# A change to a kernel

A Trainium2 kernel in Tile for eight cores. Each change is traced through the code before it is run; then its result is given, and at the end why.

## The inputs

From the reference program:

~~~python
D_MODEL = 1024
BATCH = 1
SEQ = 1024
DEPTH = 1
D_FF = 2816
RMS_EPS = 1e-6
SUBLN_EPS = 1e-5
CONV_WIDTH = 4
DN_HEADS = 8
DN_HEAD_DIM = 64
DN_WIDTH = DN_HEADS * DN_HEAD_DIM
DN_CHUNK = 64
DIFF_HEADS = 4
DIFF_HEAD_DIM = 64
DIFF_V_DIM = 2 * DIFF_HEAD_DIM
DIFF_QK_WIDTH = DIFF_HEADS * 2 * DIFF_HEAD_DIM
DIFF_V_WIDTH = DIFF_HEADS * DIFF_V_DIM
Q_BLOCK = 128
N_BRANCHES = 2
IN_SPLIT_SIZES = (3 * DN_WIDTH, DN_WIDTH, DN_HEADS, DN_HEADS, DIFF_QK_WIDTH, DIFF_QK_WIDTH, DIFF_V_WIDTH, N_BRANCHES * D_MODEL)
W_IN_COLS = sum(IN_SPLIT_SIZES)
kernel_name = "hybrid_gdn_diffattn_macaron"
~~~

## The kernel

This version passes the check below. Parts that the changes do not touch are left out, as marked.

~~~python
from contextlib import ExitStack, contextmanager
import concourse.bass as bass
from concourse import mybir
F32 = mybir.dt.float32
BF = mybir.dt.bfloat16
HF = mybir.dt.float16
HS = 2.0 ** -8
AF = mybir.ActivationFunctionType
OP = mybir.AluOpType
AX = mybir.AxisListType
P = 128
GROUPS = [list(range(8))]
EIGHT = ("core_a", "core_b", "hbm")
def input_shard_spec():
    return {
        "ffn1_w_gate": (None, None, EIGHT),
        "ffn1_w_up": (None, None, EIGHT),
        "ffn1_w_down": (None, EIGHT, None),
        "ffn2_w_gate": (None, None, EIGHT),
        "ffn2_w_up": (None, None, EIGHT),
        "ffn2_w_down": (None, EIGHT, None),
        "dn_a_log": (None, EIGHT),
        "dn_dt_bias": (None, EIGHT),
    }
def kernel(tc, ins, outs):
    nc = tc.nc
    out = outs[0]
    with ExitStack() as st:
        st.enter_context(nc.allow_low_precision(reason="fp16 activations"))
        _body(nc, tc, st, ins, out)
def _body(nc, tc, st, ins, out):
    pid = nc.partition_id()
    cst = st.enter_context(tc.sbuf_pool(name="cst", bufs=1))
    wk = st.enter_context(tc.sbuf_pool(name="wk", bufs=2))
    ps = st.enter_context(tc.psum_pool(name="ps", bufs=1))
    V, S, G, T = nc.vector, nc.scalar, nc.gpsimd, nc.tensor
    BANKS = {"f": 2, "g0": 2, "g1": 2, "t": 2}
    def pa(name="pa", dt=F32, tag="f"):
        return ps.tile([P, 512 if dt == F32 else 1024], dt, name=name, tag=tag, bufs=BANKS[tag])
    @contextmanager
    def after(*insts):
        with ExitStack() as es:
            for i in insts:
                if i is not None:
                    es.enter_context(tc.issue_after(i.ins))
            yield
    rs = [cst.tile([P, 1024], HF, name=f"rs{t}") for t in range(8)]
    hT = [cst.tile([P, 8, 8, 64], HF, name=f"hT{h}") for h in range(2)]
    ex = [cst.tile([P, 8, 192], HF, name=f"ex{h}") for h in range(2)]
    x = ins["x"]
    S.preload_act_table_set("natural_log_exp_and_others")
    x_sb = cst.tile([P, 8, 1024], BF, name="x_sb", tag="s1")
    wg1 = cst.tile([P, 8, 352], BF, name="wg1", tag="wg")
    wu1 = cst.tile([P, 8, 352], BF, name="wu1", tag="wu")
    wd1 = cst.tile([P, 3, 1024], BF, name="wd1", tag="wd")
    xo = cst.tile([P, 1024], BF, name="xo")
    g1r = cst.tile([8, P], BF, name="g1r")
    SYNC = mybir.DependencyInfo(mybir.DependencyClass.Sync, mybir.DependencyReason.DATA)
    ld_anchor = [None]
    def ld(dst, src):
        i = nc.sync.dma_start(out=dst, in_=src)
        if ld_anchor[0] is not None:
            tc.add_manual_dep(i.ins, ld_anchor[0].ins.name, SYNC, reason="bulk load out of the way of sends")
    def load_x(t):
        ld(x_sb[:, t, :], x[0, t * P:(t + 1) * P, :])
    def load_down(dst, w):
        ld(dst[:, 0:2, :], w[0, 0:256, :].rearrange("(f p) d -> p f d", p=P))
        ld(dst[0:96, 2, :], w[0, 256:352, :])
    def load_kt(dst, src):
        ld(dst, src.rearrange("(k p) c -> p k c", p=P))
    load_x(0)
# ... lines 72 to 79 left out
    ident = cst.tile([P, P], HF, name="ident")
# ... lines 81 to 83 left out
    ident_b = cst.tile([P, P], BF, name="ident_b")
    G.tensor_copy(ident_b[:], ident[:])
    nhalf = cst.tile([P, 12], F32, name="nhalf")
    G.memset(nhalf[:], -0.5)
    epst = cst.tile([P, 1], F32, name="epst")
    G.memset(epst[:], 1e-6)
    one1 = cst.tile([P, 1], F32, name="one1")
    G.memset(one1[:], 1.0)
    prow_t = cst.tile([26, P], BF, name="prow_t")
# ... lines 93 to 95 left out
    xnT = [xnp.tile([P, 8, 512], HF, name=f"xnT{h}") for h in range(2)]
    ss1 = cst.tile([P, 8], F32, name="ss1")
    rs1 = cst.tile([P, 8], F32, name="rs1")
    g1T = cst.tile([P, 8], F32, name="g1T")
# ... lines 100 to 103 left out
    def rows_rstd(t0):
        for t in (t0, t0 + 1):
            if t in (2, 3):
                jv = wk.tile([P, 1024], HF, name="jv", tag="hb", bufs=1)
                V.scalar_tensor_tensor(jv[:], x_sb[:, t, :], 1.0, x_sb[:, t, :], OP.mult, OP.mult, accum_out=ss1[:, t:t + 1])
            else:
                junk = wk.tile([P, 1024], HF, name="junk", tag="junk", bufs=1)
                S.activation(junk[:], x_sb[:, t, :], AF.Square, accum_out=ss1[:, t:t + 1])
        S.activation(ss1[:, t0:t0 + 2], ss1[:, t0:t0 + 2], AF.Ln, bias=epst[:], scale=1.0 / 1024)
        S.activation(rs1[:, t0:t0 + 2], ss1[:, t0:t0 + 2], AF.Exp, scale=-0.5)
    def x_to_T(t, tags):
        dg = wk.tile([P, P], HF, name="dg", tag="dg", bufs=3)
# ... lines 116 to 138 left out
    conv = ins["conv_qkv"][0]
# ... lines 140 to 145 left out
    alog = cst.tile([P, 1], BF, name="alog")
    dtb = cst.tile([P, 1], BF, name="dtb")
    ld(alog[:], ins["dn_a_log"][0].partition_broadcast(P))
    ld(dtb[:], ins["dn_dt_bias"][0].partition_broadcast(P))
    lamv = cst.tile([P, 4, 64], BF, name="lamv")
# ... lines 151 to 153 left out
    w1 = cst.tile([P, 8, 322], BF, name="w1")
    for j, off in enumerate([0, 512, 1024, 2064, 2576]):
        load_kt(w1[:, :, j * 64:(j + 1) * 64], w_in[:, bass.ds(pid * 64 + off, 64)])
    w2 = cst.tile([P, 8, 128], BF, name="w2", tag="w2")
    hp = pid // 2
    load_kt(w2[:, :, 0:128], w_in[:, bass.ds(hp * 128 + 3088, 128)])
    ab16 = cst.tile([P, 8, 16], BF, name="ab16")
# ... lines 161 to 165 left out
    ones_f = cst.tile([P, P], F32, name="ones_f")
    G.memset(ones_f[:], 1.0)
    U_f = cst.tile([P, P], F32, name="U_f")
    G.affine_select(out=U_f[:], in_=ones_f[:], compare_op=OP.is_ge, fill=0.0, base=0,
                    pattern=[[1, P]], channel_multiplier=-1)
    ident_f = cst.tile([P, P], F32, name="ident_f")
    G.tensor_copy(ident_f[:], ident[:])
    U_b = cst.tile([P, P], HF, name="U_b")
    G.tensor_copy(U_b[:], U_f[:])
    zer = wk.tile([P, P], BF, name="zer", tag="ub")
    G.memset(zer[:], 0.0)
    mqk = cst.tile([P, P], BF, name="mqk")
    G.affine_select(out=mqk[:], in_=zer[:], compare_op=OP.is_ge, fill=-1e30, base=0,
                    pattern=[[-1, P]], channel_multiplier=1)
    mkq = cst.tile([P, P], BF, name="mkq")
# ... lines 181 to 183 left out
    LM = cst.tile([P, 7, P], HF, name="LM")
    ub_prev = ident
    for li, b in enumerate(levels):
        nb = 2 * b
        ub = wk.tile([P, P], HF, name="ub", tag="ub")
# ... lines 189 to 198 left out
    bones = cst.tile([P, P], HF, name="bones")
# ... lines 200 to 202 left out
    selw = cst.tile([P, 240], HF, name="selw")
    G.memset(selw[:], 0.0)
    pos = cst.tile([P, 9], F32, name="pos")
    G.iota(pos[:, 0:1], [[0, 1]], base=0, channel_multiplier=1, allow_small_or_imprecise_dtypes=True)
    G.iota(pos[:, 1:9], [[128, 8]], base=0, channel_multiplier=0, allow_small_or_imprecise_dtypes=True)
    kx = cst.tile([P, 8, 68], HF, name="kx")
    qx = cst.tile([P, 8, 68], HF, name="qx")
# ... lines 210 to 213 left out
    slt = cst.tile([P, 8], F32, name="slt")
    for r in range(8):
        G.memset(slt[:, r:r + 1], 2.0 ** (-2.0 * (r // 2 + 1)))
    q_aug = [cst.tile([P, 512], HF, name=f"q_aug{h}") for h in range(2)]
    k_aug = [cst.tile([P, 512], HF, name=f"k_aug{h}") for h in range(2)]
    for h in range(2):
        G.memset(q_aug[h][64:66, :], 1.0)
    v_aug = [cst.tile([P, 4, 129], HF, name=f"v_aug{h}") for h in range(2)]
    for h in range(2):
        G.memset(v_aug[h][:, :, 128:129], 1.0)
    qkraw = cst.tile([P, 1027], HF, name="qkraw")
    vraw = cst.tile([64, 1027], HF, name="vraw")
    G.memset(qkraw[:, 0:3], 0.0)
    G.memset(vraw[:, 0:3], 0.0)
    prm = cst.tile([P, 26], F32, name="prm")
    gm32 = cst.tile([P, 16], F32, name="gm32")
    gna = cst.tile([P, 1], F32, name="gna")
    cdg = cst.tile([P, 2, 4, P], HF, name="cdg")
    nea = cst.tile([P, 1], F32, name="nea")
    nlam = cst.tile([P, 1], F32, name="nlam")
    lam_t = cst.tile([P, 2], F32, name="lam_t")
    lam_e = cst.tile([P, 3], F32, name="lam_e")
    def late_consts():
        V.tensor_reduce(selw[:, 112:128], ident[:].rearrange("p (r i) -> p i r", i=16), AX.X, OP.add)
        pprm = pa("pprm", BF)
        T.transpose(pprm[:, 0:26], prow_t[:], ident_b[0:26, 0:26])
        V.tensor_copy(prm[:], pprm[:, 0:26])
        V.tensor_scalar(gm32[:], prm[:, 0:16], 32.0, None, OP.mult)
        V.tensor_scalar(gna[:], prm[:, 24:25], 1.0 / 8, None, OP.mult)
        for tap in range(4):
            V.tensor_scalar(cdg[:, 0, tap, :], ident[:], prm[:, 16 + tap:17 + tap], None, OP.mult)
            V.tensor_scalar(cdg[0:64, 1, tap, 0:64], ident[0:64, 0:64], prm[0:64, 20 + tap:21 + tap], None, OP.mult)
        lj = wk.tile([P, 64], F32, name="lj", tag="ub")
        for j in range(2):
            V.scalar_tensor_tensor(lj[:], lamv[:, 2 * j, :], 1.0, lamv[:, 2 * j + 1, :], OP.mult, OP.mult,
                                   accum_out=lam_t[:, j:j + 1])
        slope = cst.tile([P, 1], F32, name="slope")
# ... lines 251 to 253 left out
        for h in range(2):
            ptk = pa("ptk", HF)
            for t in range(4):
                T.transpose(ptk[0:67, t * P:(t + 1) * P], kx[:, h * 4 + t, 0:67], ident[:])
            V.tensor_copy(k_aug[h][64:67, :], ptk[64:67, 0:512])
    def ffn_gu(f, rhs, wg, wu, hh):
        fs = 128 if f < 2 else 96
        pg, pu = pa("pg"), pa("pu")
        for k in range(8):
            T.matmul(pg[0:fs, :], lhsT=wg[:, k, f * P:f * P + fs], rhs=rhs(k), start=(k == 0), stop=(k == 7))
        for k in range(8):
            m = T.matmul(pu[0:fs, :], lhsT=wu[:, k, f * P:f * P + fs], rhs=rhs(k), start=(k == 0), stop=(k == 7))
        sg = wk.tile([P, 512], F32, name="sg", tag="sg")
        S.activation(sg[0:fs, :], pg[0:fs, :], AF.Silu)
        V.scalar_tensor_tensor(hh[0:fs, f, :], pu[0:fs, :], HS, sg[0:fs, :], OP.mult, OP.mult)
        return m
    def ffn_down(t, wd, hh, sem):
        tt = t % 4
        part = wk.tile([P, 1024], HF, name="part", tag="part", bufs=3)
        for c in range(2):
            pd = pa("pd")
            for f in range(3):
                fs = 128 if f < 2 else 96
                m = T.matmul(pd[:], lhsT=hh[0:fs, f, tt * P:(tt + 1) * P], rhs=wd[0:fs, f, c * 512:(c + 1) * 512],
                             start=(f == 0), stop=(f == 2))
            if c == 0:
                S.copy(part[:, 0:512], pd[:])
            else:
                V.tensor_copy(part[:, 512:1024], pd[:])
        inc = cc.remote_dma_broadcast_einops(rs[t][:], part[:], remote_sem=sem, rearrange="R (S i) d -> S (R i) d")
        cc.wait_inc(sem, inc, acquire=[rs[t][:]])
        return m
    def reduce_half(th, resid, xn, tag, tiles=None):
        tiles = tiles or [4 * th + tt for tt in range(4)]
        ss = wk.tile([P, 2], F32, name="ssn", tag="ssn")
# ... lines 289 to 294 left out
        jk = wk.tile([P, 1024], HF, name="junk", tag="junk", bufs=1)
# ... lines 296 to 301 left out
    def row_rstd(r, ss, on_act=False):
        rsd = wk.tile([P, 2], F32, name="rsd", tag="rsd")
        if on_act:
            V.tensor_scalar(rsd[r, 0:1], ss[r, 0:1], ss[r, 1:2], 1024e-6, OP.add, OP.add)
            S.activation(rsd[r, 1:2], rsd[r, 0:1], AF.Ln)
            S.activation(rsd[r, 1:2], rsd[r, 1:2], AF.Exp, scale=-0.5)
            return rsd
        G.tensor_scalar(rsd[r, 0:1], ss[r, 0:1], ss[r, 1:2], 1024e-6, OP.add, OP.add)
        G.tensor_tensor(rsd[r, 1:2], rsd[r, 0:1], nhalf[r, 0:1], OP.pow)
        return rsd
    def norm_T(th, xn, ss, goff, dst, tag, on_act=False):
        r = slice(th * 64, th * 64 + 64)
        rsd = row_rstd(r, ss, on_act)
        hb = wk.tile([P, 1024], HF, name="hb", tag="hb", bufs=1)
        V.tensor_scalar(hb[r, 0:512], xn[r, 0:512], rsd[r, 1:2], None, OP.mult)
        S.activation(hb[r, 512:1024], xn[r, 512:1024], AF.Copy, scale=rsd[r, 1:2])
        for h in range(2):
            pt = pa("ptn", HF, tag=tag)
            for k in range(4):
                m = T.transpose(pt[:, k * 64:(k + 1) * 64], hb[r, (4 * h + k) * P:(4 * h + k + 1) * P], ident[r, r])
            V.tensor_tensor(dst[:, 4 * h:4 * h + 4, :], pt[:, 0:256].rearrange("p (k c) -> p k c", k=4),
                            gm32[:, goff + 4 * h:goff + 4 * h + 4].unsqueeze(2).to_broadcast([P, 4, 64]), OP.mult)
    def gather(th, src, sem):
        inc = cc.remote_dma_broadcast_einops(hT[th][:], src, remote_sem=sem, repeat="R p k i -> S p R k i")
        cc.wait_inc(sem, inc, acquire=[hT[th][:]])
    x1 = cst.tile([P, 1024], F32, name="x1")
    ho = [cst.tile([P, 8, 64], HF, name=f"ho{h}") for h in range(2)]
    hoa = cst.tile([P, 8, P], HF, name="hoa", tag="x2")
    hv = [hT[h][:].rearrange("p r k (t i) -> p k t r i", i=16) for h in range(2)]
    gth = cst.tile([P, 2048], HF, name="gth")
    zs = cst.tile([P, 512], HF, name="zs")
    kqT = [cst.tile([64, 4, 2, P], HF, name=f"kqT{h}") for h in range(2)]
    ods = [cst.tile([P, 192], HF, name=f"od{t}") for t in range(8)]
    H = [{}, {}]
# ... lines 336 to 338 left out
    def sem():
        return next(sem_i)
    hhA = wk.tile([P, 3, 512], HF, name="hh", tag="hh")
# ... lines 342 to 349 left out
    hhB = wk.tile([P, 3, 512], HF, name="hh", tag="hh")
# ... lines 351 to 363 left out
    hd = st.enter_context(tc.sbuf_pool(name="hd", bufs=1))
    wg2 = cst.tile([P, 8, 352], BF, name="wg2", tag="wg")
    wu2 = cst.tile([P, 8, 352], BF, name="wu2", tag="wu")
    wd2 = cst.tile([P, 3, 1024], BF, name="wd2", tag="wd")
    wo = cst.tile([P, 8, 1024], BF, name="wo", tag="s1")
    def load_gw(c):
        w = cst.tile([P, 8, 512], BF, name=f"gw{c}", tag=f"gw{c % 2}")
        load_kt(w[:], w_in[:, gcols[c]:gcols[c] + 512])
        gw.append(w)
    def proj1(hf):
        c0 = hf * 512
        pA, pB = pa("pA"), pa("pB")
        for k in range(8):
            m = T.matmul(pA[:], lhsT=w1[:, k, 0:128], rhs=hv[hf][:, k], start=(k == 0), stop=(k == 7))
            if k == 0:
                H[hf]["pA"] = m
        for k in range(8):
            m = T.matmul(pB[:], lhsT=w1[:, k, 128:256], rhs=hv[hf][:, k], start=(k == 0), stop=(k == 7))
        S.copy(qkraw[:, 3 + c0:515 + c0], pA[:])
        V.tensor_copy(vraw[:, 3 + c0:515 + c0], pB[0:64, :])
        S.mul(q_aug[hf][0:64, :], pB[64:128, :], 0.125)
        return m
    def proj2(hf):
        pC, pD = pa("pC"), pa("pD")
        for k in range(8):
            T.matmul(pC[0:66, :], lhsT=w1[:, k, 256:322], rhs=hv[hf][:, k], start=(k == 0), stop=(k == 7))
        for k in range(8):
            m = T.matmul(pD[:], lhsT=w2[:, k, :], rhs=hv[hf][:, k], start=(k == 0), stop=(k == 7))
        H[hf]["pD"] = m
        abr = hd.tile([P, 512], F32, name="abr", tag="fa", bufs=3)
        S.copy(abr[64:66, :], pC[64:66, :])
        V.tensor_copy(k_aug[hf][0:64, :], pC[0:64, :])
        pab = pa("pab")
        for n in range(4):
            T.transpose(pab[:, 2 * n:2 * n + 2], abr[64:66, n * P:(n + 1) * P], ident_f[64:66, 64:66])
        yb_ = hd.tile([P, 2, 4], F32, name="yb_", bufs=2)
        V.tensor_copy(yb_[:], pab[:, 0:8].rearrange("p (n a) -> p a n", a=2))
        V.tensor_scalar(yb_[:, 0, :], yb_[:, 0, :], dtb[:], None, OP.add)
        ny = hd.tile([P, 2, 4], F32, name="ny", bufs=2)
        V.scalar_tensor_tensor(ny[:, 0, :], yb_[:, 0, :], -1.0, yb_[:, 0, :], OP.mult, OP.min)
        V.tensor_scalar(ny[:, 1, :], yb_[:, 1, :], -1.0, 80.0, OP.mult, OP.min)
        H[hf].update(yb=yb_, ny=ny)
        vdT = hd.tile([P, 512], HF, name="vdT", tag="mA", bufs=2)
        S.copy(vdT[:], pD[:])
        ptv = pa("ptv", HF)
        for n in range(4):
            T.transpose(ptv[:, n * P:(n + 1) * P], vdT[:, n * P:(n + 1) * P], ident[:])
        V.tensor_copy(v_aug[hf][:, :, 0:128], ptv[:, 0:512].rearrange("p (n c) -> p n c", n=4))
    def conv(hf):
        c0 = hf * 512
        pq, pv = pa("pq", tag=f"g{hf}"), pa("pv", tag=f"g{hf}")
        for tap in range(4):
            T.matmul(pq[:], lhsT=cdg[:, 0, tap, :], rhs=qkraw[:, c0 + tap:c0 + tap + 512], start=(tap == 0), stop=(tap == 3))
        for tap in range(4):
            T.matmul(pv[0:64, :], lhsT=cdg[0:64, 1, tap, 0:64], rhs=vraw[:, c0 + tap:c0 + tap + 512],
                     start=(tap == 0), stop=(tap == 3))
        qks = hd.tile([P, 512], HF, name="qks", tag="qks", bufs=1)
        vs = hd.tile([64, 512], HF, name="vs", tag="vs", bufs=1)
        a1 = S.activation(qks[:], pq[:], AF.Silu)
        a2 = S.activation(vs[:], pv[0:64, :], AF.Silu)
        with after(a1, a2):
            les = S.preload_act_table_set("natural_log_exp_and_others")
        H[hf].update(qks=qks, vs=vs, les=les)
    def gdn_pre(hf):
        with after(H[hf]["les"]):
            if hf == 0:
                S.activation(lam_e[:, 2:3], alog[:], AF.Exp)
                V.tensor_scalar(nea[:], lam_e[:, 2:3], -1.0, None, OP.mult)
            gdn_pre2(hf, H[hf]["qks"], H[hf]["vs"])
            if hf == 0:
                S.activation(lam_e[:, 0:2], lam_t[:], AF.Exp)
                V.tensor_tensor(nlam[:], lam_e[:, 1:2], lam_e[:, 0:1], OP.subtract)
                V.tensor_scalar(nlam[:], nlam[:], -0.2, None, OP.add)
    def gdn_pre2(hf, qks, vs):
        h = H[hf]
        yb_ = h["yb"]
        sqk = hd.tile([P, 512], HF, name="sqk", tag="ha", bufs=2)
        V.tensor_tensor(sqk[:], qks[:], qks[:], OP.mult)
        pn = pa("pn", tag=f"g{hf}")
        T.matmul(pn[:], lhsT=bones[:], rhs=sqk[:], start=True, stop=True)
        rq = hd.tile([P, 512], F32, name="rq", tag="fa", bufs=3)
        S.activation(rq[:], pn[:], AF.Ln, bias=epst[:])
        S.activation(rq[:], rq[:], AF.Exp, scale=-0.5)
        kq = kqT[hf]
        V.tensor_tensor(kq[:, :, 0, :], qks[64:128, :].rearrange("p (n c) -> p n c", n=4),
                        rq[64:128, :].rearrange("p (n c) -> p n c", n=4), OP.mult)
        V.scalar_tensor_tensor(kq[:, :, 1, :], qks[0:64, :].rearrange("p (n c) -> p n c", n=4), 0.125,
                               rq[0:64, :].rearrange("p (n c) -> p n c", n=4), OP.mult, OP.mult)
        ny = h["ny"]
        S.activation(ny[:], ny[:], AF.Exp)
        beta = hd.tile([P, 4], F32, name="beta", bufs=2)
        V.tensor_scalar(beta[:], ny[:, 1, :], 1.0, None, OP.add)
        S.activation(ny[:, 0, :], ny[:, 0, :], AF.Ln, bias=one1[:])
        gg = hd.tile([P, 4], F32, name="gg", bufs=2)
        V.scalar_tensor_tensor(gg[:], yb_[:, 0, :], 0.0, ny[:, 0, :], OP.max, OP.add)
        V.tensor_scalar(gg[:], gg[:], nea[:], None, OP.mult)
        V.reciprocal(beta[:], beta[:])
        h["pgcm"] = None
        pgc = pa("pgc", tag=f"g{hf}")
        h["pgcm"] = T.matmul(pgc[:, 0:4], lhsT=U_f[:], rhs=gg[:], start=True, stop=True)
        T.matmul(pgc[:, 4:8], lhsT=ones_f[:], rhs=gg[:], start=True, stop=True)
        gcs = hd.tile([P, 3, 4], F32, name="gcs", bufs=2)
        V.tensor_copy(gcs[:, 0:3:2, :], pgc[:, 0:8].rearrange("p (a b) -> p a b", a=2))
        V.tensor_tensor(gcs[:, 1, :], gcs[:, 2, :], gcs[:, 0, :], OP.subtract)
        egs = hd.tile([P, 3, 4], F32, name="egs", bufs=2)
        S.activation(egs[:], gcs[:], AF.Exp)
        gU = hd.tile([P, 4, P], F32, name="gU", tag="fa", bufs=3)
        for n in range(4):
# ... lines 472 to 474 left out
        rel = hd.tile([P, 4, P], F32, name="rel", tag="fa", bufs=3)
        for n in range(4):
            V.tensor_scalar(rel[:, n, :], prow[:, n * P:(n + 1) * P], gcs[:, 0, n:n + 1], 0.0, OP.subtract, OP.min)
        dm = hd.tile([P, 4, P], HF, name="dm", bufs=2)
        S.activation(dm[:], rel[:], AF.Exp)
        egr = hd.tile([64, 4, P], HF, name="egr", tag="ha", bufs=2)
        S.activation(egr[:].rearrange("p n c -> p (n c)"), prow[0:64, :], AF.Exp)
        V.tensor_tensor(dm[:], dm[:], U_b[:].unsqueeze(1).to_broadcast([P, 4, P]), OP.mult)
        qdec = hd.tile([64, 4, P], HF, name="qdec", bufs=2)
        V.tensor_tensor(qdec[:], kq[:, :, 1, :], egr[:], OP.mult)
        ptkv = pa("ptkv", HF, tag=f"g{hf}")
        for n in range(4):
            T.transpose(ptkv[:, n * P:n * P + 64], kq[:, n, 0, :], ident[0:64, 0:64])
            T.transpose(ptkv[:, n * P + 64:(n + 1) * P], vs[:, n * P:(n + 1) * P], ident[0:64, 0:64])
        pkv = ptkv[:, 0:512].rearrange("p (n c) -> p n c", n=4)
        rhsw = hd.tile([P, 4, P], HF, name="rhsw", bufs=2)
        r192 = hd.tile([P, 4, 192], HF, name="r192", bufs=2)
        V.tensor_tensor(rhsw[:, :, 0:64], pkv[:, :, 0:64], egs[:, 0, :].unsqueeze(2).to_broadcast([P, 4, 64]), OP.mult)
        S.copy(rhsw[:, :, 64:128], pkv[:, :, 64:128])
        V.tensor_tensor(r192[:, :, 0:64], pkv[:, :, 0:64], egs[:, 1, :].unsqueeze(2).to_broadcast([P, 4, 64]), OP.mult)
        Bm = hd.tile([P, 4, P], HF, name="Bm", bufs=2)
        for n2 in range(2):
            pk = pa("pk", tag=f"g{hf}")
            for n in range(2 * n2, 2 * n2 + 2):
                o = (n % 2) * 256
                T.matmul(pk[:, o:o + 256], lhsT=kq[:, n, 0, :], rhs=kq[:, n, :, :].rearrange("p a c -> p (a c)"),
                         start=True, stop=True)
                V.scalar_tensor_tensor(Bm[:, n, :], pk[:, o:o + 128], beta[:, n:n + 1], dm[:, n, :], OP.mult, OP.mult)
            V.tensor_tensor(r192[:, 2 * n2:2 * n2 + 2, 64:192], pk[:].rearrange("p (n c) -> p n c", n=2)[:, :, 128:256],
                            dm[:, 2 * n2:2 * n2 + 2, :], OP.mult)
        h.update(beta=beta, egs=egs, qdec=qdec, rhsw=rhsw, r192=r192, Bm=Bm)
    def gdn_levels(hf, g_anchor=None):
        h = H[hf]
        Bm = h["Bm"]
        X = hd.tile([P, 4, P], HF, name="X", bufs=3)
        Y = hd.tile([P, 4, P], HF, name="Y", bufs=3)
        identb = ident[:].unsqueeze(1).to_broadcast([P, 4, P])
        for li, b in enumerate(levels):
            BL = hd.tile([P, 4, P], HF, name="BL", tag="BL", bufs=3)
            E = V if li == 0 else G
            E.tensor_tensor(BL[:], Bm[:], LM[:, li, :].unsqueeze(1).to_broadcast([P, 4, P]), OP.mult)
            if b == 1:
                py = pa("py", tag=f"g{hf}")
                for n in range(4):
                    sl = py[:, n * P:(n + 1) * P]
                    T.matmul(sl, lhsT=BL[:, n, :], rhs=ident[:], start=True, stop=False)
                    T.matmul(sl, lhsT=ident[:], rhs=ident[:], start=False, stop=True)
                S.copy(Y[:].rearrange("p n c -> p (n c)"), py[:])
                V.tensor_tensor(X[:], identb, BL[:], OP.add)
                yield
                continue
            pq_ = pa("pq_", tag=f"g{hf}")
            for n in range(4):
                T.matmul(pq_[:, n * P:(n + 1) * P], lhsT=BL[:, n, :], rhs=Y[:, n, :], start=True, stop=True)
            Q = hd.tile([P, 4, P], HF, name="Q", bufs=2)
            S.copy(Q[:].rearrange("p n c -> p (n c)"), pq_[:])
            if b < 64:
                py = pa("py", tag=f"g{hf}")
                for n in range(4):
                    sl = py[:, n * P:(n + 1) * P]
                    T.matmul(sl, lhsT=X[:, n, :], rhs=Q[:, n, :], start=True, stop=True)
                Y2 = hd.tile([P, 4, P], HF, name="Y", bufs=3)
                V.tensor_tensor(Y2[:], Y[:], py[:].rearrange("p (n c) -> p n c", n=4), OP.add)
            px = pa("px", tag=f"g{hf}")
            for n in range(4):
                sl = px[:, n * P:(n + 1) * P]
                T.matmul(sl, lhsT=ident[:], rhs=X[:, n, :], start=True, stop=False)
                m = T.matmul(sl, lhsT=Q[:, n, :], rhs=X[:, n, :], start=False, stop=True)
            X2 = hd.tile([P, 4, P], HF, name="X", bufs=3)
            h[f"xc{li}"] = S.copy(X2[:].rearrange("p n c -> p (n c)"), px[:])
            X, Y = X2, Y2
            h[f"lev{li}"] = m
            h["X"] = X
            yield
    def gdn_out(hf):
        h = H[hf]
        beta, egs, qdec, rhsw, r192, X = (h[k] for k in ("beta", "egs", "qdec", "rhsw", "r192", "X"))
        pw = pa("pw", tag=f"g{hf}")
        for n in range(4):
            T.matmul(pw[:, n * P:(n + 1) * P], lhsT=X[:, n, :], rhs=rhsw[:, n, :], start=True, stop=True)
        wu = hd.tile([P, 4, P], HF, name="wu", bufs=2)
        V.tensor_tensor(wu[:], pw[:].rearrange("p (n c) -> p n c", n=4), beta[:].unsqueeze(2).to_broadcast([P, 4, P]), OP.mult)
        AnT = hd.tile([64, 4, 64], HF, name="AnT", bufs=2)
        Qe = hd.tile([64, 4, P], HF, name="Qe", bufs=2)
        Bs = hd.tile([64, 4, 64], F32, name="Bs", bufs=2)
        pb = pa("pb", tag=f"g{hf}")
        for n2 in range(2):
            p19 = pa("p19", tag=f"g{hf}")
            for n in range(2 * n2, 2 * n2 + 2):
                o = (n % 2) * 256
                T.matmul(p19[0:64, o:o + 192], lhsT=wu[:, n, 0:64], rhs=r192[:, n, :], start=True, stop=True)
                T.matmul(pb[0:64, n * 64:(n + 1) * 64], lhsT=r192[:, n, 0:64], rhs=wu[:, n, 64:128], start=True, stop=True)
                V.scalar_tensor_tensor(AnT[:, n, :], ident[0:64, 0:64], egs[0:64, 2, n:n + 1], p19[0:64, o:o + 64],
                                       OP.mult, OP.subtract)
            V.tensor_tensor(Qe[:, 2 * n2:2 * n2 + 2, :], qdec[:, 2 * n2:2 * n2 + 2, :],
                            p19[0:64, :].rearrange("p (n c) -> p n c", n=2)[:, :, 64:192], OP.subtract)
        S.copy(Bs[:].rearrange("p n c -> p (n c)"), pb[0:64, 0:256])
        for n in range(4):
            t = hf * 4 + n
            if t < 7:
                st_new = cst.tile([64, 64], HF, name=f"st{t}")
                if t == 0:
                    V.tensor_copy(st_new[:], Bs[:, n, :])
                else:
                    pS = pa("pS", tag=f"g{hf}")
                    T.matmul(pS[0:64, 0:64], lhsT=AnT[:, n, :], rhs=stt[t - 1][:], start=True, stop=True)
                    V.tensor_tensor(st_new[:], Bs[:, n, :], pS[0:64, 0:64], OP.add)
                stt[t] = st_new
            po_ = pa("po_", tag=f"g{hf}")
            T.matmul(po_[:, 0:64], lhsT=r192[:, n, 64:192], rhs=wu[:, n, 64:128], start=True, stop=(t == 0))
            if t:
                T.matmul(po_[:, 0:64], lhsT=Qe[:, n, :], rhs=stt[t - 1][:], start=False, stop=True)
            S.copy(ods[t][:, 128:192], po_[:, 0:64])
    def attn_scores(i):
        hf, n = divmod(i, 4)
        q = q_aug[hf][:, n * P:(n + 1) * P]
        mx = hd.tile([P, 2], F32, name="mx", bufs=2)
# ... lines 592 to 604 left out
    def attn_probs(i):
        hf, n = divmod(i, 4)
# ... lines 607 to 610 left out
        pTt = hd.tile([P, 8, P], HF, name="pTt", bufs=2)
# ... lines 612 to 621 left out
    def attn_pv(i, pTt):
        pv_ = pa("pv_", tag="t")
        for j in range(i + 1):
            T.matmul(pv_[:, 0:129], lhsT=pTt[:, j, :], rhs=v_aug[j // 4][:, j % 4, :], start=(j == 0), stop=(j == i))
        rc = hd.tile([P, 1], F32, name="rc", bufs=2)
        V.reciprocal(rc[:], pv_[:, 128:129])
        V.tensor_scalar(ods[i][:, 0:128], pv_[:, 0:128], rc[:], None, OP.mult)
# ... lines 629 to 641 left out
    def send_od(i):
        hf, n = divmod(i, 4)
        s = sem()
        r0 = hf * 64 + 16 * n
        inc = cc.remote_dma_broadcast_einops(ex[hf][r0:r0 + 16, :, :], ods[i][:], remote_sem=s,
                                             rearrange="R (S i) f -> S i R f")
        cc.wait_inc(s, inc, acquire=[ex[hf][r0:r0 + 16, :, :]])
    def merge(hf, tag):
        r = slice(hf * 64, hf * 64 + 64)
        e = ex[hf]
        oa = hd.tile([P, 4, P], F32, name="oa", tag="fa", bufs=3)
        for h in range(4):
            V.scalar_tensor_tensor(oa[r, h, :], e[r, 2 * h + 1, 0:128], nlam[r, :], e[r, 2 * h, 0:128], OP.mult, OP.add)
        sq = wk.tile([P, 512], F32, name="sg", tag="sg")
        sq2 = wk.tile([P, 512], F32, name="sg", tag="sg")
        ssm = hd.tile([P, 2, 12], F32, name="ssm", bufs=2)
        S.activation(sq2[r, :].rearrange("p (h c) -> p h c", h=8), e[r, :, 128:192], AF.Square)
        S.activation(sq[r, :], oa[r].rearrange("p h c -> p (h c)"), AF.Square)
        V.tensor_reduce(ssm[r, 0, 4:12], sq2[r, :].rearrange("p (h c) -> p h c", h=8), AX.X, OP.add)
        V.tensor_reduce(ssm[r, 0, 0:4], sq[r, :].rearrange("p (h c) -> p h c", h=4), AX.X, OP.add)
        V.tensor_scalar(ssm[r, 1, 0:4], ssm[r, 0, 0:4], 1.0 / 128, 1e-5, OP.mult, OP.add)
        V.tensor_scalar(ssm[r, 1, 4:12], ssm[r, 0, 4:12], 1.0 / 64, 1e-6, OP.mult, OP.add)
        S.activation(ssm[r, 1, :], ssm[r, 1, :], AF.Ln)
        S.activation(ssm[r, 1, :], ssm[r, 1, :], AF.Exp, scale=-0.5)
        rm = ssm[r, 1, :]
        om = wk.tile([P, 1024], HF, name="om", tag="part", bufs=3)
        og = hd.tile([P, 512], HF, name="og", tag="mA", bufs=2)
        V.tensor_tensor(og[r, :].rearrange("p (h c) -> p h c", h=8), e[r, :, 128:192],
                        zs[r, :].rearrange("p (h c) -> p h c", h=8), OP.mult)
        V.tensor_tensor(om[r, 0:512].rearrange("p (h c) -> p h c", h=4), oa[r], rm[:, 0:4].unsqueeze(2).to_broadcast([64, 4, P]), OP.mult)
        V.tensor_tensor(om[r, 512:1024].rearrange("p (h c) -> p h c", h=8), og[r, :].rearrange("p (h c) -> p h c", h=8),
                        rm[:, 4:12].unsqueeze(2).to_broadcast([64, 8, 64]), OP.mult)
        omT = hd.tile([P, 8, 64], HF, name="omT", tag="mA", bufs=2)
        for c in range(2):
            pto = pa("pto", HF, tag=tag)
            for k in range(4):
                T.transpose(pto[:, k * 64:(k + 1) * 64], om[r, (c * 4 + k) * P:(c * 4 + k + 1) * P], ident[r, r])
            dst = omT[:, c * 4:c * 4 + 4, :].rearrange("p k c -> p (k c)")
            if c == 0:
                V.tensor_scalar(dst, pto[:, 0:256], prm[:, 25:26], 0.8 / 8, OP.mult, OP.mult)
            else:
                S.activation(dst, pto[:, 0:256], AF.Copy, scale=gna[:])
        mg = wk.tile([P, 1024], HF, name="mg", tag="part", bufs=3)
        for c in range(2):
            cs = slice(c * 512, (c + 1) * 512)
            ya, yb = pa("ya", tag=tag), pa("yb", tag=tag)
            for k in range(4):
                T.matmul(yb[r, :], lhsT=omT[:, k, :], rhs=wab[1][:, k, cs], start=(k == 0), stop=(k == 3))
            for k in range(4):
                T.matmul(ya[r, :], lhsT=omT[:, 4 + k, :], rhs=wab[0][:, k, cs], start=(k == 0), stop=(k == 3))
            ta = wk.tile([P, 512], HF, name="ta", tag="sg")
            tb_ = wk.tile([P, 512], HF, name="tb_", tag="sg")
            V.tensor_tensor(tb_[r, :], gth[r, 1024 + c * 512:1536 + c * 512], yb[r, :], OP.mult)
            V.tensor_tensor(ta[r, :], gth[r, cs], ya[r, :], OP.mult)
            V.tensor_tensor(mg[r, cs], ta[r, :], tb_[r, :], OP.add)
        mgT = hd.tile([P, 8, 64], HF, name="mgT", tag="mA", bufs=2)
        for c in range(2):
            ptm = pa("ptm", HF, tag=tag)
            for k in range(4):
                T.transpose(ptm[:, k * 64:(k + 1) * 64], mg[r, (c * 4 + k) * P:(c * 4 + k + 1) * P], ident[r, r])
            dst = mgT[:, c * 4:c * 4 + 4, :].rearrange("p k c -> p (k c)")
            if c == 0:
                V.tensor_copy(dst, ptm[:, 0:256])
            else:
                S.copy(dst, ptm[:, 0:256])
        ss = wk.tile([P, 2], F32, name="ssn", tag="ssn")
        jk = wk.tile([P, 1024], HF, name="junk", tag="junk", bufs=1)
        for c in range(2):
            cs = slice(c * 512, (c + 1) * 512)
            pw_ = pa("pwo", tag=tag)
            for k in range(8):
                T.matmul(pw_[r, :], lhsT=mgT[:, k, :], rhs=wo[:, k, cs], start=(k == 0), stop=(k == 7))
            V.scalar_tensor_tensor(x2[r, cs], pw_[r, :], 8.0, x1[r, cs], OP.mult, OP.add)
            S.activation(jk[r, cs], x2[r, cs], AF.Square, accum_out=ss[r, c:c + 1])
        norm_T(hf, x2, ss, 8, ho[hf][:], tag, hf == 0)
        gather(hf, ho[hf][:], sem())
    x3 = cst.tile([P, 1024], F32, name="x3", tag="x1")
    yo = cst.tile([P, 1024], BF, name="yo", tag="xo")
    fin = [h[:].rearrange("p r k i -> p (r k i)").rearrange("p (t d) -> p t d", t=4).bitcast(BF) for h in hT]
    def final(tiles, tag):
        th = tiles[0] // 4
        n = 16 * len(tiles)
        ss = reduce_half(th, x2, x3, tag, tiles)
        r = slice(16 * tiles[0], 16 * tiles[0] + n)
        rsd = row_rstd(r, ss)
        for c in range(2):
            cs = slice(c * 512, (c + 1) * 512)
            V.scalar_tensor_tensor(yo[r, cs], x3[r, cs], rsd[r, 1:2], fng[r, cs], OP.mult, OP.mult)
        for t in tiles:
            s = sem()
            dst = fin[th][:, t % 4, :]
            inc = cc.remote_dma_broadcast_einops(dst, yo[16 * t:16 * t + 16, :], remote_sem=s, repeat="R i d -> S (R i) d")
            cc.wait_inc(s, inc, acquire=[dst])
            ld(out[0, t * P:(t + 1) * P, :], dst)
    def gates_steps():
        for c in range(5):
            if c >= 2:
                load_gw(c)
            w = gw[c]
            pt = pa("pgt")
            for k in range(8):
                T.matmul(pt[:], lhsT=hoa[:, k, :], rhs=w[:, k, :], start=(k == 0), stop=(k == 7))
            e = wk.tile([P, 512], F32, name="sg", tag="sg")
            S.activation(e[:], pt[:], AF.Exp, scale=-1.0)
            S.activation(e[:], e[:], AF.Ln, bias=one1[:])
            if c == 0:
                S.activation(e[:], e[:], AF.Exp, scale=-1.0)
                V.tensor_tensor(zs[:], pt[:], e[:], OP.mult)
            else:
                S.activation(gth[:, (c - 1) * 512:c * 512], e[:], AF.Exp, scale=-1.0)
            yield
    def weave(main, *fills):
        for _ in main:
            for f in fills:
                next(f, None)
    def drain(*gens):
        for g in gens:
            for _ in g:
                pass
    anc = proj1(0)
    conv(0)
    ld_anchor[0] = H[0]["pA"]
    load_gw(0)
    load_gw(1)
    ld_anchor[0] = None
    with after(anc):
        ss = reduce_half(1, xo, x1, "t")
    with after(H[1]["acc"]):
        proj2(0)
    norm_T(1, x1, ss, 0, ho[1][:], "t")
    gather(1, ho[1][:], sem())
    G.tensor_copy(hoa[:, :, 64:128], ho[1][:])
    gdn_pre(0)
    at, gt, lv, lv1 = attn_steps(0), gates_steps(), gdn_levels(0), gdn_levels(1)
    ld_anchor[0] = H[0]["prow"]
    for k in range(4):
# ... lines 778 to 781 left out
    ld_anchor[0] = None
    def step(g, n=1):
        for _ in range(n):
            next(g, None)
    step(at, 2)
    step(lv)
    step(at, 2)
    step(lv)
    with after(H[0]["pgcm"]):
        proj1(1)
        conv(1)
    step(lv)
    step(at, 2)
    step(gt)
    with after(H[0]["pgcm"]):
        proj2(1)
    gdn_pre(1)
    step(lv)
    step(at, 2)
    step(gt)
    step(lv)
    step(lv1)
    step(at, 2)
    step(gt)
    step(lv)
    step(lv1)
    step(at, 2)
    step(gt)
    step(lv)
    step(lv1)
    drain(at)
    gdn_out(0)
    for i in range(4):
        send_od(i)
    drain(gt)
    wab = [cst.tile([P, 4, 1024], BF, name=f"wab{j}", tag=f"gw{1 - j}") for j in range(2)]
    load_kt(wab[0][:], ins["w_branch_a"][0])
    load_kt(wab[1][:], ins["w_branch_b"][0])
    fng = cst.tile([P, 1024], BF, name="fng", tag="w2")
    ld(fng[:], ins["final_norm"][:].partition_broadcast(P))
    V.tensor_scalar(fng[:], fng[:], 32.0, None, OP.mult)
    x2 = cst.tile([P, 1024], F32, name="x2", tag="x2")
    at = attn_steps(1)
    step(at, 2)
    step(lv1)
    step(at, 2)
    step(lv1)
    step(at, 2)
    step(lv1)
    with after(H[1]["lev3"]):
        merge(0, "f")
    step(at, 2)
    step(lv1)
    step(at, 2)
    gdn_out(1)
    drain(at)
    for i in range(4, 8):
        send_od(i)
    hh = [wk.tile([P, 3, 512], HF, name="hh", tag="hh") for _ in range(2)]
# ... lines 841 to 845 left out
    anc = ffn_gu(0, lambda k: hv[1][:, k], wg2, wu2, hh[1])
    with after(anc):
        final([0, 1, 2, 3], "g0")
    for f in range(1, 3):
        ffn_gu(f, lambda k: hv[1][:, k], wg2, wu2, hh[1])
    for t in range(4, 8):
        ffn_down(t, wd2, hh[1], sem())
        if t == 6:
            final([4, 5], "g1")
    final([6, 7], "t")
~~~

## The check

Each version is built for the chip and then run in the instruction-level simulator with its race detector on. The run must end, and the outputs must be finite and agree with the reference within bounds. A version can fail by a data race, a semaphore race, a deadlock, NaN or inf, wrong values, a read of memory that it has not written, or a refusal by the build. The simulator fills memory that was never written with NaN and refuses most reads of bytes that still belong to an earlier tile. Tile gives a tile its slot at its first write; tiles of one tag take their slots in the order in which the code first writes them, while other ready work may be reordered; a deadlock over slots is found when the kernel is built. The race detector takes semaphore waits and drains, with what follows from them, as order. Queue order serves between TensorE's matmuls and transposes, except in the row-tile case below; on another engine it does not order a compute instruction's write after an earlier compute instruction's read, whatever the distance. It also counts as data races, when nothing orders them, two engines on one PSUM bank and 32-partition quadrant, reads included; two matmuls from different row tiles of one tiling mode into one bank and quadrant; and two Pool instructions in which different Q7 cores both read or both write the same 16 partitions, the cores being counted from each operand's start partition. A wait on an engine's compute instruction covers its earlier compute instructions. Most reads of SBUF or PSUM bytes last written under another tensor's name are refused, padding included.

## Change 1, to the kernel above

~~~diff
--- before.py
+++ after.py
@@ -228,6 +228,7 @@
     prm = cst.tile([P, 26], F32, name="prm")
     gm32 = cst.tile([P, 16], F32, name="gm32")
     gna = cst.tile([P, 1], F32, name="gna")
+    sub8 = cst.tile([P, 1], F32, name="sub8")
     cdg = cst.tile([P, 2, 4, P], HF, name="cdg")
     nea = cst.tile([P, 1], F32, name="nea")
     nlam = cst.tile([P, 1], F32, name="nlam")
@@ -239,6 +240,7 @@
         T.transpose(pprm[:, 0:26], prow_t[:], ident_b[0:26, 0:26])
         V.tensor_copy(prm[:], pprm[:, 0:26])
         V.tensor_scalar(gm32[:], prm[:, 0:16], 32.0, None, OP.mult)
+        V.tensor_scalar(sub8[:], prm[:, 25:26], 0.8 / 8, None, OP.mult)
         V.tensor_scalar(gna[:], prm[:, 24:25], 1.0 / 8, None, OP.mult)
         for tap in range(4):
             V.tensor_scalar(cdg[:, 0, tap, :], ident[:], prm[:, 16 + tap:17 + tap], None, OP.mult)
@@ -419,10 +421,18 @@
                      start=(tap == 0), stop=(tap == 3))
         qks = hd.tile([P, 512], HF, name="qks", tag="qks", bufs=1)
         vs = hd.tile([64, 512], HF, name="vs", tag="vs", bufs=1)
-        a1 = S.activation(qks[:], pq[:], AF.Silu)
-        a2 = S.activation(vs[:], pv[0:64, :], AF.Silu)
-        with after(a1, a2):
-            les = S.preload_act_table_set("natural_log_exp_and_others")
+        les = None
+        if hf == 0:
+            a1 = S.activation(qks[:], pq[:], AF.Silu)
+            a2 = S.activation(vs[:], pv[0:64, :], AF.Silu)
+            with after(a1, a2):
+                les = S.preload_act_table_set("natural_log_exp_and_others")
+        else:
+            for src, dst, n in ((pq, qks, P), (pv, vs, 64)):
+                e = hd.tile([P, 512], F32, name="es", tag="fa", bufs=3)
+                S.activation(e[0:n, :], src[0:n, :], AF.Exp, scale=-1.0)
+                V.tensor_scalar(e[0:n, :], e[0:n, :], 1.0, -1.0, OP.add, OP.pow)
+                V.tensor_tensor(dst[:], src[0:n, :], e[0:n, :], OP.mult)
         H[hf].update(qks=qks, vs=vs, les=les)
     def gdn_pre(hf):
         with after(H[hf]["les"]):
@@ -458,10 +468,14 @@
         V.scalar_tensor_tensor(gg[:], yb_[:, 0, :], 0.0, ny[:, 0, :], OP.max, OP.add)
         V.tensor_scalar(gg[:], gg[:], nea[:], None, OP.mult)
         V.reciprocal(beta[:], beta[:])
-        h["pgcm"] = None
         pgc = pa("pgc", tag=f"g{hf}")
         h["pgcm"] = T.matmul(pgc[:, 0:4], lhsT=U_f[:], rhs=gg[:], start=True, stop=True)
         T.matmul(pgc[:, 4:8], lhsT=ones_f[:], rhs=gg[:], start=True, stop=True)
+        if hf == 0:
+            with after(h["pgcm"]):
+                h["projB"] = proj1(1)
+            st_ = after(h["projB"])
+            st_.__enter__()
         gcs = hd.tile([P, 3, 4], F32, name="gcs", bufs=2)
         V.tensor_copy(gcs[:, 0:3:2, :], pgc[:, 0:8].rearrange("p (a b) -> p a b", a=2))
         V.tensor_tensor(gcs[:, 1, :], gcs[:, 2, :], gcs[:, 0, :], OP.subtract)
@@ -502,15 +516,17 @@
                 V.scalar_tensor_tensor(Bm[:, n, :], pk[:, o:o + 128], beta[:, n:n + 1], dm[:, n, :], OP.mult, OP.mult)
             V.tensor_tensor(r192[:, 2 * n2:2 * n2 + 2, 64:192], pk[:].rearrange("p (n c) -> p n c", n=2)[:, :, 128:256],
                             dm[:, 2 * n2:2 * n2 + 2, :], OP.mult)
+        if hf == 0:
+            st_.__exit__(None, None, None)
         h.update(beta=beta, egs=egs, qdec=qdec, rhsw=rhsw, r192=r192, Bm=Bm)
     def gdn_levels(hf, g_anchor=None):
         h = H[hf]
         Bm = h["Bm"]
-        X = hd.tile([P, 4, P], HF, name="X", bufs=3)
-        Y = hd.tile([P, 4, P], HF, name="Y", bufs=3)
+        X = hd.tile([P, 4, P], HF, name="X", tag=f"X{hf}", bufs=2)
+        Y = hd.tile([P, 4, P], HF, name="Y", tag=f"Y{hf}", bufs=2)
         identb = ident[:].unsqueeze(1).to_broadcast([P, 4, P])
         for li, b in enumerate(levels):
-            BL = hd.tile([P, 4, P], HF, name="BL", tag="BL", bufs=3)
+            BL = hd.tile([P, 4, P], HF, name="BL", tag=f"BL{hf}", bufs=2)
             E = V if li == 0 else G
             E.tensor_tensor(BL[:], Bm[:], LM[:, li, :].unsqueeze(1).to_broadcast([P, 4, P]), OP.mult)
             if b == 1:
@@ -526,21 +542,21 @@
             pq_ = pa("pq_", tag=f"g{hf}")
             for n in range(4):
                 T.matmul(pq_[:, n * P:(n + 1) * P], lhsT=BL[:, n, :], rhs=Y[:, n, :], start=True, stop=True)
-            Q = hd.tile([P, 4, P], HF, name="Q", bufs=2)
+            Q = hd.tile([P, 4, P], HF, name="Q", tag=f"Q{hf}", bufs=1)
             S.copy(Q[:].rearrange("p n c -> p (n c)"), pq_[:])
             if b < 64:
                 py = pa("py", tag=f"g{hf}")
                 for n in range(4):
                     sl = py[:, n * P:(n + 1) * P]
                     T.matmul(sl, lhsT=X[:, n, :], rhs=Q[:, n, :], start=True, stop=True)
-                Y2 = hd.tile([P, 4, P], HF, name="Y", bufs=3)
+                Y2 = hd.tile([P, 4, P], HF, name="Y", tag=f"Y{hf}", bufs=2)
                 V.tensor_tensor(Y2[:], Y[:], py[:].rearrange("p (n c) -> p n c", n=4), OP.add)
             px = pa("px", tag=f"g{hf}")
             for n in range(4):
                 sl = px[:, n * P:(n + 1) * P]
                 T.matmul(sl, lhsT=ident[:], rhs=X[:, n, :], start=True, stop=False)
                 m = T.matmul(sl, lhsT=Q[:, n, :], rhs=X[:, n, :], start=False, stop=True)
-            X2 = hd.tile([P, 4, P], HF, name="X", bufs=3)
+            X2 = hd.tile([P, 4, P], HF, name="X", tag=f"X{hf}", bufs=2)
             h[f"xc{li}"] = S.copy(X2[:].rearrange("p n c -> p (n c)"), px[:])
             X, Y = X2, Y2
             h[f"lev{li}"] = m
@@ -650,8 +666,7 @@
         r = slice(hf * 64, hf * 64 + 64)
         e = ex[hf]
         oa = hd.tile([P, 4, P], F32, name="oa", tag="fa", bufs=3)
-        for h in range(4):
-            V.scalar_tensor_tensor(oa[r, h, :], e[r, 2 * h + 1, 0:128], nlam[r, :], e[r, 2 * h, 0:128], OP.mult, OP.add)
+        V.scalar_tensor_tensor(oa[r], e[r, 1:8:2, 0:128], nlam[r, :], e[r, 0:8:2, 0:128], OP.mult, OP.add)
         sq = wk.tile([P, 512], F32, name="sg", tag="sg")
         sq2 = wk.tile([P, 512], F32, name="sg", tag="sg")
         ssm = hd.tile([P, 2, 12], F32, name="ssm", bufs=2)
@@ -665,11 +680,8 @@
         S.activation(ssm[r, 1, :], ssm[r, 1, :], AF.Exp, scale=-0.5)
         rm = ssm[r, 1, :]
         om = wk.tile([P, 1024], HF, name="om", tag="part", bufs=3)
-        og = hd.tile([P, 512], HF, name="og", tag="mA", bufs=2)
-        V.tensor_tensor(og[r, :].rearrange("p (h c) -> p h c", h=8), e[r, :, 128:192],
-                        zs[r, :].rearrange("p (h c) -> p h c", h=8), OP.mult)
         V.tensor_tensor(om[r, 0:512].rearrange("p (h c) -> p h c", h=4), oa[r], rm[:, 0:4].unsqueeze(2).to_broadcast([64, 4, P]), OP.mult)
-        V.tensor_tensor(om[r, 512:1024].rearrange("p (h c) -> p h c", h=8), og[r, :].rearrange("p (h c) -> p h c", h=8),
+        V.tensor_tensor(om[r, 512:1024].rearrange("p (h c) -> p h c", h=8), e[r, :, 128:192],
                         rm[:, 4:12].unsqueeze(2).to_broadcast([64, 8, 64]), OP.mult)
         omT = hd.tile([P, 8, 64], HF, name="omT", tag="mA", bufs=2)
         for c in range(2):
@@ -678,32 +690,28 @@
                 T.transpose(pto[:, k * 64:(k + 1) * 64], om[r, (c * 4 + k) * P:(c * 4 + k + 1) * P], ident[r, r])
             dst = omT[:, c * 4:c * 4 + 4, :].rearrange("p k c -> p (k c)")
             if c == 0:
-                V.tensor_scalar(dst, pto[:, 0:256], prm[:, 25:26], 0.8 / 8, OP.mult, OP.mult)
+                S.activation(dst, pto[:, 0:256], AF.Copy, scale=sub8[:])
             else:
-                S.activation(dst, pto[:, 0:256], AF.Copy, scale=gna[:])
-        mg = wk.tile([P, 1024], HF, name="mg", tag="part", bufs=3)
+                V.tensor_tensor(omT[:, 4:8, :], pto[:, 0:256].rearrange("p (k c) -> p k c", k=4),
+                                zs[:].rearrange("p (k c) -> p k c", k=4)[:, :, r], OP.mult)
+        mgT = hd.tile([P, 8, 64], HF, name="mgT", tag="mA", bufs=2)
+        g3 = gth[:].rearrange("p (j c) -> p j c", j=16)
+        ya, yb = pa("ya", tag=tag), pa("yb", tag=tag)
         for c in range(2):
-            cs = slice(c * 512, (c + 1) * 512)
-            ya, yb = pa("ya", tag=tag), pa("yb", tag=tag)
-            for k in range(4):
-                T.matmul(yb[r, :], lhsT=omT[:, k, :], rhs=wab[1][:, k, cs], start=(k == 0), stop=(k == 3))
-            for k in range(4):
-                T.matmul(ya[r, :], lhsT=omT[:, 4 + k, :], rhs=wab[0][:, k, cs], start=(k == 0), stop=(k == 3))
-            ta = wk.tile([P, 512], HF, name="ta", tag="sg")
-            tb_ = wk.tile([P, 512], HF, name="tb_", tag="sg")
-            V.tensor_tensor(tb_[r, :], gth[r, 1024 + c * 512:1536 + c * 512], yb[r, :], OP.mult)
-            V.tensor_tensor(ta[r, :], gth[r, cs], ya[r, :], OP.mult)
-            V.tensor_tensor(mg[r, cs], ta[r, :], tb_[r, :], OP.add)
-        mgT = hd.tile([P, 8, 64], HF, name="mgT", tag="mA", bufs=2)
-        for c in range(2):
-            ptm = pa("ptm", HF, tag=tag)
-            for k in range(4):
-                T.transpose(ptm[:, k * 64:(k + 1) * 64], mg[r, (c * 4 + k) * P:(c * 4 + k + 1) * P], ident[r, r])
-            dst = mgT[:, c * 4:c * 4 + 4, :].rearrange("p k c -> p (k c)")
-            if c == 0:
-                V.tensor_copy(dst, ptm[:, 0:256])
-            else:
-                S.copy(dst, ptm[:, 0:256])
+            cs = slice(c * 256, (c + 1) * 256)
+            for j in range(4 * c, 4 * c + 4):
+                for k in range(4):
+                    T.matmul(yb[:, j * 64:(j + 1) * 64], lhsT=wab[1][:, k, j * P:(j + 1) * P], rhs=omT[:, k, :],
+                             start=(k == 0), stop=(k == 3))
+            for j in range(4 * c, 4 * c + 4):
+                for k in range(4):
+                    T.matmul(ya[:, j * 64:(j + 1) * 64], lhsT=wab[0][:, k, j * P:(j + 1) * P], rhs=omT[:, 4 + k, :],
+                             start=(k == 0), stop=(k == 3))
+            ta = wk.tile([P, 4, 64], HF, name="ta", tag="ta")
+            tb_ = wk.tile([P, 4, 64], HF, name="tb_", tag="tb")
+            V.tensor_tensor(tb_[:], g3[:, 8 + 4 * c:12 + 4 * c, r], yb[:, cs].rearrange("p (j c) -> p j c", j=4), OP.mult)
+            V.tensor_tensor(ta[:], g3[:, 4 * c:4 * c + 4, r], ya[:, cs].rearrange("p (j c) -> p j c", j=4), OP.mult)
+            V.tensor_tensor(mgT[:, 4 * c:4 * c + 4, :], ta[:], tb_[:], OP.add)
         ss = wk.tile([P, 2], F32, name="ssn", tag="ssn")
         jk = wk.tile([P, 1024], HF, name="junk", tag="junk", bufs=1)
         for c in range(2):
@@ -739,14 +747,16 @@
                 load_gw(c)
             w = gw[c]
             pt = pa("pgt")
-            for k in range(8):
-                T.matmul(pt[:], lhsT=hoa[:, k, :], rhs=w[:, k, :], start=(k == 0), stop=(k == 7))
+            for j in range(4):
+                for k in range(8):
+                    T.matmul(pt[:, j * P:(j + 1) * P], lhsT=w[:, k, j * P:(j + 1) * P], rhs=hoa[:, k, :],
+                             start=(k == 0), stop=(k == 7))
             e = wk.tile([P, 512], F32, name="sg", tag="sg")
             S.activation(e[:], pt[:], AF.Exp, scale=-1.0)
             S.activation(e[:], e[:], AF.Ln, bias=one1[:])
             if c == 0:
                 S.activation(e[:], e[:], AF.Exp, scale=-1.0)
-                V.tensor_tensor(zs[:], pt[:], e[:], OP.mult)
+                V.scalar_tensor_tensor(zs[:], pt[:], gna[:], e[:], OP.mult, OP.mult)
             else:
                 S.activation(gth[:, (c - 1) * 512:c * 512], e[:], AF.Exp, scale=-1.0)
             yield
@@ -783,33 +793,27 @@
     def step(g, n=1):
         for _ in range(n):
             next(g, None)
-    step(at, 2)
+    conv(1)
     step(lv)
     step(at, 2)
     step(lv)
-    with after(H[0]["pgcm"]):
-        proj1(1)
-        conv(1)
+    step(gt)
+    proj2(1)
     step(lv)
     step(at, 2)
-    step(gt)
-    with after(H[0]["pgcm"]):
-        proj2(1)
     gdn_pre(1)
     step(lv)
+    step(gt)
     step(at, 2)
-    step(gt)
     step(lv)
     step(lv1)
     step(at, 2)
-    step(gt)
     step(lv)
     step(lv1)
-    step(at, 2)
     step(gt)
+    drain(at)
     step(lv)
     step(lv1)
-    drain(at)
     gdn_out(0)
     for i in range(4):
         send_od(i)
@@ -850,6 +854,4 @@
         ffn_gu(f, lambda k: hv[1][:, k], wg2, wu2, hh[1])
     for t in range(4, 8):
         ffn_down(t, wd2, hh[1], sem())
-        if t == 6:
-            final([4, 5], "g1")
-    final([6, 7], "t")
+    final([4, 5, 6, 7], "t")
~~~

### Trace

1. The hunks in order.
- `sub8` [P,1] F32 is added in cst and written in `late_consts` from `prm[:, 25:26]`.
- `conv(1)` computes silu by Exp, add/pow and multiply, with two `es` tiles in tag `fa` (3 slots). `les` is None for that half.
- `gdn_pre2(0)` calls `proj1(1)` after the first `pgc` matmul and holds an `after(projB)` context until `Bm` is done.
- `gdn_levels` gets tags per half: X, Y, BL with 2 slots, Q with 1.
- `merge`: one strided instruction fills `oa`; `og` goes; the norm and gate factors move behind the transpose; `ya`/`yb` come out transposed straight into `mgT`; tags `ta` and `tb` are new.
- `gates_steps` swaps operands, and `zs` takes `gna`.
- The step schedule changes, and the last `final` takes tiles 4 to 7 on tag `t`.

2. `sub8`. Its source `prm` is written two lines above it, in the same function that writes `gm32`. `merge` reads it as `scale=sub8[:]`, the same kind of operand as `gna[:]` before. The value 0.8/8 matches the old product.

3. `conv(1)` operands. For (pq, qks, 128) and (pv, vs, 64), `S.activation(e[0:n, :], src[0:n, :], AF.Exp, scale=-1.0)` reads PSUM rows that the matmuls wrote: all of pq, rows 0:64 of pv. `V.tensor_scalar(e, e, 1.0, -1.0, OP.add, OP.pow)` is meant to give 1/(1+exp(-x)). The multiply has one PSUM input and one SBUF input, both from partition 0, within the one-PSUM-input rule that the Trainium skill's PSUM page gives for VectorE. Can inf arise? Only for x below about -88; projected and convolved normalised activations are far from that.

4. Slots of `fa`, in first-write order: abr0 slot 0, rq0 slot 1, gU0 slot 2, rel0 slot 0, es(pq) slot 1, es(pv) slot 2, abr1 slot 0. Is a tile needed by its own predecessor's release? rq0 and gU0 end inside `gdn_pre2(0)`; rel0 ends at the dm Exp; each es ends at its multiply. Nothing there depends on a later `fa` tile, so no cycle forms. `qks` and `vs` have one slot; their half-0 readers (`sqk`, `kq`, `ptkv`) are all issued in `gdn_pre(0)`, before `conv(1)`.

5. `proj1(1)` inside `gdn_pre2(0)`. It reads `hv[1]`, filled by `gather(1, ...)`, which stands before `gdn_pre(0)`, and Tile has the acquire of `hT[1]`. It writes `qkraw[:, 515:1027]`; `conv(0)` reads at most 3+512 = 515 columns, so 0:515. Its pA and pB take the two `f` slots and are emptied by its own copies. Could the ordering contexts loop? pgcm precedes projB, which precedes the later TensorE work of `gdn_pre2(0)`; pgcm needs only earlier work, and the peers' gather sends precede all this. The outer `after(les)` binds ScalarE to an earlier instruction. `with after(None)` for half 1 is admitted by `if i is not None`. `st_` is entered and exited under the same `hf == 0`.

6. Level tags, half 0. Trip 0 (b=1): BL slot 0, Y slot 0, X slot 0. Trip 1: BL slot 1, Q slot 0; Y2 goes to slot 1 while Y is read; X2 to slot 1. Trip 2: the next Y needs slot 0, whose readers were trip 1's `pq_` matmuls and `Y2` add; the next X needs slot 0, last read by trip 1's `px` matmuls. Q's single slot is freed by those same `px` matmuls, before trip 2's Q copy can matter. Trip 6 (b=64) writes only X. So two and one suffice.

7. Space. Growth is X, Y, BL +1 KiB each, `ta` and `tb` 1 KiB each, `sub8` 32 B: 3072+2048+32 = 5152 B. Printed tiles, earlier: cst 143712 B, wk 21888, hd 46912, total 212512 B, just under about 208 KiB. That version builds, and perhaps the approximate 208 KiB is not the builder's limit here. The new printed total is 217664 B against 229376 B active; unseen attention tiles are not in it, so this remains a risk without a failing count.

8. Step counts. `lv` is stepped before and after the first `at` pair, then after `proj2(1)`, after `gdn_pre(1)`, and three more times: 7, equal to the seven levels of `LM`, so `h["X"]` is final at `gdn_out(0)`. `lv1` gets 3, then 3, then 1; `lev3` exists before `merge(0, "f")`. `proj2(1)` sets `yb` before `gdn_pre(1)`, and `conv(1)` sets `qks`. `gt` gets 3 steps and `drain(gt)` the other two, before `wab` takes gw1 and gw0. The body of `attn_steps` is left out.

9. Gates. `lhsT=w[:, k, j*128:...]`, `rhs=hoa[:, k, :]` puts column j*128+p on partition p, token on the free axis at j*128+token. Does `start` of j=1 destroy j=0? The group for j=0 is complete; the Trainium skill's PSUM page says only bits are cleared, not data. `zs` = pt·gna·sigmoid, with gna per partition p, the same partition at which the old scale met the transposed block.

10. `merge` indices. `omT[:, 4:8, :]` multiplies pto [128,4,64] by `zs` viewed [128,4,128] at tokens `r` (0:64 or 64:128): column block k against j=k, matching. `g3` has J = (c-1)*4+j; branch a has J 0..7 and b 8..15. At c=0, b reads 8:12 and a 0:4; at c=1, 12:16 and 4:8. `yb[:, j*64:...]` with `lhsT=wab[1][:, k, j*P:...]` holds output columns of block j, and `mgT[:, 4c:4c+4]` covers all 8 blocks for `pw_`. The `oa` instruction uses `1:8:2` and `0:8:2`, four odd and four even heads, as the loop did.

11. PSUM sharing in `merge`. At c=1 TensorE writes columns 256:512 of `yb` while VectorE's c=0 read concerns 0:256 of the same bank. Are they unordered? Both name one tile, and Tile serialises two engines on one bank of a tensor. Every group in 0:256 has stopped, so the later `start` loses nothing. `ya` and `yb` fill the tag's two slots; both pto tiles are drained by then, and `pwo` follows the last add. In tag `mA`, omT and mgT hold the two slots with vdT dead.

12. `final([4,5,6,7], "t")`: rows 64:128, four sends into `fin[1]`, in the form of the call for tiles 0 to 3. Reductions need every core's down results, which follow its reads of `hv[1]`. The body of `reduce_half` is partly left out.

13. No fault was found. The riskiest new access is the `yb`/`ya` bank reused across c, closed by Tile's bank ordering and by completed groups; the remaining doubts are SBUF space and VectorE's pow. The forecast is a pass.

Verdict before the run: it passes the check (chance of passing: 80 in 100).

### Result

The version was refused by the build.

~~~text
ValueError: Not enough space for pool "hd" with 48.8125 kb per partition, max_allocated=0 in MemoryType.SB. There was 44.09375 kb per partition left
Pool allocated at kernel.py:414
~~~

## Why change 1 failed

Another version passed the same check. Against the failing version:

~~~diff
--- before.py
+++ after.py
@@ -431,7 +431,8 @@
             for src, dst, n in ((pq, qks, P), (pv, vs, 64)):
                 e = hd.tile([P, 512], F32, name="es", tag="fa", bufs=3)
                 S.activation(e[0:n, :], src[0:n, :], AF.Exp, scale=-1.0)
-                V.tensor_scalar(e[0:n, :], e[0:n, :], 1.0, -1.0, OP.add, OP.pow)
+                V.tensor_scalar(e[0:n, :], e[0:n, :], 1.0, None, OP.add)
+                V.reciprocal(e[0:n, :], e[0:n, :])
                 V.tensor_tensor(dst[:], src[0:n, :], e[0:n, :], OP.mult)
         H[hf].update(qks=qks, vs=vs, les=les)
     def gdn_pre(hf):
@@ -489,7 +490,7 @@
         rel = hd.tile([P, 4, P], F32, name="rel", tag="fa", bufs=3)
         for n in range(4):
             V.tensor_scalar(rel[:, n, :], prow[:, n * P:(n + 1) * P], gcs[:, 0, n:n + 1], 0.0, OP.subtract, OP.min)
-        dm = hd.tile([P, 4, P], HF, name="dm", bufs=2)
+        dm = hd.tile([P, 4, P], HF, name="dm", bufs=1)
         S.activation(dm[:], rel[:], AF.Exp)
         egr = hd.tile([64, 4, P], HF, name="egr", tag="ha", bufs=2)
         S.activation(egr[:].rearrange("p n c -> p (n c)"), prow[0:64, :], AF.Exp)
@@ -568,11 +569,11 @@
         pw = pa("pw", tag=f"g{hf}")
         for n in range(4):
             T.matmul(pw[:, n * P:(n + 1) * P], lhsT=X[:, n, :], rhs=rhsw[:, n, :], start=True, stop=True)
-        wu = hd.tile([P, 4, P], HF, name="wu", bufs=2)
+        wu = hd.tile([P, 4, P], HF, name="wu", bufs=1)
         V.tensor_tensor(wu[:], pw[:].rearrange("p (n c) -> p n c", n=4), beta[:].unsqueeze(2).to_broadcast([P, 4, P]), OP.mult)
-        AnT = hd.tile([64, 4, 64], HF, name="AnT", bufs=2)
-        Qe = hd.tile([64, 4, P], HF, name="Qe", bufs=2)
-        Bs = hd.tile([64, 4, 64], F32, name="Bs", bufs=2)
+        AnT = hd.tile([64, 4, 64], HF, name="AnT", bufs=1)
+        Qe = hd.tile([64, 4, P], HF, name="Qe", bufs=1)
+        Bs = hd.tile([64, 4, 64], F32, name="Bs", bufs=1)
         pb = pa("pb", tag=f"g{hf}")
         for n2 in range(2):
             p19 = pa("p19", tag=f"g{hf}")
@@ -707,8 +708,8 @@
                 for k in range(4):
                     T.matmul(ya[:, j * 64:(j + 1) * 64], lhsT=wab[0][:, k, j * P:(j + 1) * P], rhs=omT[:, 4 + k, :],
                              start=(k == 0), stop=(k == 3))
-            ta = wk.tile([P, 4, 64], HF, name="ta", tag="ta")
-            tb_ = wk.tile([P, 4, 64], HF, name="tb_", tag="tb")
+            ta = wk.tile([P, 4, 64], HF, name="ta", tag="ta", bufs=1)
+            tb_ = wk.tile([P, 4, 64], HF, name="tb_", tag="tb", bufs=1)
             V.tensor_tensor(tb_[:], g3[:, 8 + 4 * c:12 + 4 * c, r], yb[:, cs].rearrange("p (j c) -> p j c", j=4), OP.mult)
             V.tensor_tensor(ta[:], g3[:, 4 * c:4 * c + 4, r], ya[:, cs].rearrange("p (j c) -> p j c", j=4), OP.mult)
             V.tensor_tensor(mgT[:, 4 * c:4 * c + 4, :], ta[:], tb_[:], OP.add)
~~~

The message gives the size of pool `hd`, 48.8125 KiB, and the space left, 44.09375 KiB: 4.71875 KiB (4832 B) too little.

The change grows three pools. In `hd`, X, Y and BL had 3 shared slots each; `tag=f"X{hf}"`, `tag=f"Y{hf}"` and `tag=f"BL{hf}"` with `bufs=2` make 4 each, at 1024 B a tile, so +3072 B. Q stays at two slots in all. In `wk`, `ta` and `tb_` leave tag `sg`, which keeps its size, for tags `ta` and `tb` of two 512 B slots: +2048 B. In `cst`, `sub8` takes 32 B padded. The total is 5152 B, so by the message the passing kernel had 320 B spare.

The printed `hd` tiles add up to 46912 + 3072 = 49984 B, exactly 48.8125 KiB.

The repair takes one slot from dm, wu, Qe and Bs (1024 B each) and AnT (512 B): 4608 B in `hd`. `bufs=1` on `ta` and `tb_` frees 1024 B in `wk`. Together that is 5632 B, which leaves 800 B spare: a cure. The split of `pow` into add and `V.reciprocal` frees nothing.

The deciding rule, that a pool must fit in what earlier pools leave, comes from the message.

On a chip. The build refuses this version, so no program exists and nothing reaches a chip.

The trace in hindsight. Step 7 went wrong. These numbers hold: `hd` 46912 B before and 5152 B of growth. But finding 212512 B against about 208 KiB, it wrote "the approximate 208 KiB is not the builder's limit here" and compared 217664 B with "229376 B active". That gave the kernel the whole 16 KiB that the Trainium skill's SBUF page reserves for DMA descriptors. A passing total just under an approximate bound showed a nearly full memory, not a free reserve; by the message the printed tiles had room for 212832 B (212512 + 320), which is about 208 KiB and not 16 KiB more. The "unseen attention tiles" add nothing to `hd`, whose printed sum already equals the message's.

Step 6 says that at b=64 the loop "writes only X"; it also writes BL and Q. The slot argument stands. Step 1 says that the norm and gate factors move behind the transpose; only the gate `zs` does, since `rm` is still applied before it and `gna` was already applied after it.

Step 13 kept VectorE's pow as a doubt, but step 3 checked only its arithmetic; the PSUM rule there concerns the multiply. The printed passing kernel issues `OP.pow` on `G`. The check did not get far enough to show whether pow works on VectorE; the passing version lacks that line.

To carry over. When a change splits pool tags or adds tags with the default `bufs`, add up slots times padded bytes for every pool. If the passing total already sits near the 208 KiB that the Trainium skill gives as usable, count any growth of several KiB as a refusal rather than borrowing the 16 KiB reserve.
